# Later transpose fetches and separate last-group slots in attention, and a split fp32r product for the mLSTM numerator

A Trainium2 kernel in Tile, reviewed for correctness before it was run.

## The reference

~~~python
import math
import jax
import jax.numpy as jnp
from jax import lax
import numpy as np
D_MODEL = 2048
BATCH = 1
SEQ = 256
DEPTH = 2
N_MIXERS = 2
ATT_HEADS = 16
ATT_HEAD_DIM = D_MODEL // ATT_HEADS
DILATED_PATTERNS = ((128, 1), (512, 4), (2048, 16))
ATT_BLOCK = 128
LSTM_HEADS = 4
LSTM_V_DIM = D_MODEL // LSTM_HEADS
LSTM_QK_DIM = LSTM_V_DIM // 2
LSTM_QK_WIDTH = LSTM_HEADS * LSTM_QK_DIM
LSTM_IN_WIDTH = 2 * LSTM_QK_WIDTH + 2 * D_MODEL + 2 * LSTM_HEADS
LSTM_CHUNK = 64
LSTM_CONV = 4
FFN_DIM = ((8 * D_MODEL // 3 + 255) // 256) * 256
FFN_CONV = 3
NORM_EPS = 1e-6
kernel_name = 'hybrid_dilated_attn_mlstm_convffn'
def rms_norm(x, g):
    xf = x.astype(jnp.float32)
    y = xf * lax.rsqrt(jnp.mean(xf * xf, axis=-1, keepdims=True) + NORM_EPS)
    return y * g.astype(jnp.float32)
def causal_dwconv(x, w, b):
    K = w.shape[0]
    S = x.shape[1]
    xp = jnp.pad(x, ((0, 0), (K - 1, 0), (0, 0)))
    y = b
    for j in range(K):
        y = y + w[j] * xp[:, j:j + S]
    return y
def dilated_branch(q, k, v, window, dil):
    B, H, S, hd = q.shape
    n_sub = -(-S // dil)
    nb = -(-n_sub // ATT_BLOCK)
    lp = nb * ATT_BLOCK
    pad = lp * dil - S
    def to_blocks(t):
        t = jnp.pad(t, ((0, 0), (0, 0), (0, pad), (0, 0)))
        t = t.reshape(B, H, lp, dil, hd).transpose(0, 1, 3, 2, 4)
        return t.reshape(B, H, dil, nb, ATT_BLOCK, hd)
    def with_prev(t):
        prev = jnp.pad(t[:, :, :, :-1], ((0, 0), (0, 0), (0, 0), (1, 0), (0, 0), (0, 0)))
        return jnp.concatenate([prev, t], axis=4)
    qb = to_blocks(q)
    kb = with_prev(to_blocks(k))
    vb = with_prev(to_blocks(v))
    s = jnp.einsum('bhrnid,bhrnjd->bhrnij', qb, kb)
    i = jnp.arange(ATT_BLOCK)[:, None]
    j = jnp.arange(2 * ATT_BLOCK)[None, :]
    dist = ATT_BLOCK + i - j
    band = (dist >= 0) & (dist <= window // dil)
    has_prev = (jnp.arange(nb) > 0)[:, None, None] | (j >= ATT_BLOCK)[None]
    valid = band[None] & has_prev
    s = jnp.where(valid, s, -jnp.inf)
    mx = jnp.max(s, axis=-1, keepdims=True)
    p = jnp.exp(s - mx)
    den = jnp.sum(p, axis=-1)
    o = jnp.einsum('bhrnij,bhrnjd->bhrnid', p, vb) / den[..., None]
    lse = mx[..., 0] + jnp.log(den)
    o = o.reshape(B, H, dil, lp, hd).transpose(0, 1, 3, 2, 4).reshape(B, H, lp * dil, hd)[:, :, :S]
    lse = lse.reshape(B, H, dil, lp).transpose(0, 1, 3, 2).reshape(B, H, lp * dil)[:, :, :S]
    return o, lse
def dilated_attention(x, norm_g, w_qkv, q_gain, k_gain, w_o):
    B, S, _ = x.shape
    h = rms_norm(x, norm_g).astype(x.dtype)
    z = (h @ w_qkv).reshape(B, S, 3, ATT_HEADS, ATT_HEAD_DIM)
    z = z.astype(jnp.float32).transpose(2, 0, 3, 1, 4)
    q = rms_norm(z[0], q_gain) * (ATT_HEAD_DIM ** -0.5)
    k = rms_norm(z[1], k_gain)
    v = z[2]
    outs = []
    lses = []
    for window, dil in DILATED_PATTERNS:
        o, l = dilated_branch(q, k, v, window, dil)
        outs.append(o)
        lses.append(l)
    wts = jax.nn.softmax(jnp.stack(lses), axis=0)
    o = jnp.einsum('gbhs,gbhsd->bshd', wts, jnp.stack(outs)).reshape(B, S, D_MODEL)
    return o.astype(x.dtype) @ w_o
def mlstm_mixer(x, norm_g, w_in, gate_bias, conv_w, conv_b, head_gain, w_out):
    B, S, _ = x.shape
    H, dk, dv, L = LSTM_HEADS, LSTM_QK_DIM, LSTM_V_DIM, LSTM_CHUNK
    QKW = LSTM_QK_WIDTH
    h = rms_norm(x, norm_g).astype(x.dtype)
    z = h @ w_in
    qk = jax.nn.silu(causal_dwconv(z[..., :2 * QKW], conv_w, conv_b)).astype(jnp.float32)
    q = qk[..., :QKW].reshape(B, S, H, dk).transpose(0, 2, 1, 3)
    k = qk[..., QKW:].reshape(B, S, H, dk).transpose(0, 2, 1, 3) * (dk ** -0.5)
    v = z[..., 2 * QKW:2 * QKW + D_MODEL].astype(jnp.float32).reshape(B, S, H, dv).transpose(0, 2, 1, 3)
    o_gate = jax.nn.sigmoid(z[..., 2 * QKW + D_MODEL:2 * QKW + 2 * D_MODEL].astype(jnp.float32))
    gates = (z[..., 2 * QKW + 2 * D_MODEL:].astype(jnp.float32) + gate_bias.astype(jnp.float32)).transpose(0, 2, 1)
    log_i = gates[:, :H]
    log_f = jax.nn.log_sigmoid(gates[:, H:])
    nc = S // L
    def chunks(t):
        return jnp.moveaxis(t.reshape((B, H, nc, L) + t.shape[3:]), 2, 0)
    causal = jnp.tril(jnp.ones((L, L), dtype=bool))
    def step(carry, inp):
        C, n, m = carry
        qc, kc, vc, lic, lfc = inp
        b = jnp.cumsum(lfc, axis=-1)
        D = jnp.where(causal, b[..., :, None] - b[..., None, :] + lic[..., None, :], -jnp.inf)
        g = b + m[..., None]
        m_t = jnp.maximum(g, jnp.max(D, axis=-1))
        P = jnp.exp(D - m_t[..., None])
        inter = jnp.exp(g - m_t)
        W = P * jnp.einsum('bhld,bhsd->bhls', qc, kc)
        num = inter[..., None] * jnp.einsum('bhld,bhde->bhle', qc, C) + jnp.einsum('bhls,bhse->bhle', W, vc)
        den = inter * jnp.einsum('bhld,bhd->bhl', qc, n) + jnp.sum(W, axis=-1)
        h_c = num / jnp.maximum(jnp.abs(den), jnp.exp(-m_t))[..., None]
        bL = b[..., -1]
        a = bL[..., None] - b + lic
        m_new = jnp.maximum(bL + m, jnp.max(a, axis=-1))
        decay = jnp.exp(bL + m - m_new)
        wts = jnp.exp(a - m_new[..., None])
        C_new = decay[..., None, None] * C + jnp.einsum('bhs,bhsd,bhse->bhde', wts, kc, vc)
        n_new = decay[..., None] * n + jnp.einsum('bhs,bhsd->bhd', wts, kc)
        return (C_new, n_new, m_new), h_c
    init = (jnp.zeros((B, H, dk, dv), jnp.float32), jnp.zeros((B, H, dk), jnp.float32), jnp.zeros((B, H), jnp.float32))
    _, hs = lax.scan(step, init, (chunks(q), chunks(k), chunks(v), chunks(log_i), chunks(log_f)))
    hs = jnp.moveaxis(hs, 0, 2).reshape(B, H, S, dv).transpose(0, 2, 1, 3)
    hs = rms_norm(hs, head_gain.reshape(H, dv)).reshape(B, S, D_MODEL) * o_gate
    return hs.astype(x.dtype) @ w_out
def conv_ffn(x, norm_g, w_up, conv_w, conv_b, w_down):
    h = rms_norm(x, norm_g).astype(x.dtype)
    u = causal_dwconv(h @ w_up, conv_w, conv_b)
    gate = u[..., :FFN_DIM]
    up = u[..., FFN_DIM:]
    return (jax.nn.silu(gate) * up) @ w_down
def setup_inputs(seed: int = 0) -> dict:
    key = jax.random.key(seed)
    ks = jax.random.split(key, 24)
    n_a = (DEPTH + 1) // 2
    n_b = DEPTH // 2
    res = (2 * DEPTH) ** -0.5
    f32 = jnp.float32
    def nrm(k, shape, scale):
        return scale * jax.random.normal(k, shape, f32)
    def gain(k, shape):
        return 1.0 + nrm(k, shape, 0.05)
    def conv_init(k, n, width, ch):
        ident = jnp.zeros((width, ch), f32).at[width - 1].set(1.0)
        return ident[None] + nrm(k, (n, width, ch), 0.3)
    x = jax.random.normal(ks[0], (BATCH, SEQ, D_MODEL), f32)
    lstm_gate_bias = jnp.concatenate([
        nrm(ks[8], (n_b, LSTM_HEADS), 0.1),
        jnp.linspace(3.0, 6.0, LSTM_HEADS, dtype=f32)[None] + nrm(ks[9], (n_b, LSTM_HEADS), 0.1)], axis=1)
    return {
        'x': x,
        'attn_norm': gain(ks[1], (n_a, D_MODEL)),
        'attn_w_qkv': nrm(ks[2], (n_a, D_MODEL, 3 * D_MODEL), D_MODEL ** -0.5),
        'attn_q_gain': gain(ks[3], (n_a, ATT_HEAD_DIM)),
        'attn_k_gain': gain(ks[4], (n_a, ATT_HEAD_DIM)),
        'attn_w_o': nrm(ks[5], (n_a, D_MODEL, D_MODEL), res * D_MODEL ** -0.5),
        'lstm_norm': gain(ks[6], (n_b, D_MODEL)),
        'lstm_w_in': nrm(ks[7], (n_b, D_MODEL, LSTM_IN_WIDTH), D_MODEL ** -0.5),
        'lstm_gate_bias': lstm_gate_bias,
        'lstm_conv_w': conv_init(ks[10], n_b, LSTM_CONV, 2 * LSTM_QK_WIDTH),
        'lstm_conv_b': nrm(ks[11], (n_b, 2 * LSTM_QK_WIDTH), 0.01),
        'lstm_head_gain': gain(ks[12], (n_b, D_MODEL)),
        'lstm_w_out': nrm(ks[13], (n_b, D_MODEL, D_MODEL), res * D_MODEL ** -0.5),
        'ffn_norm': gain(ks[14], (DEPTH, D_MODEL)),
        'ffn_w_up': nrm(ks[15], (DEPTH, D_MODEL, 2 * FFN_DIM), D_MODEL ** -0.5),
        'ffn_conv_w': conv_init(ks[16], DEPTH, FFN_CONV, 2 * FFN_DIM),
        'ffn_conv_b': nrm(ks[17], (DEPTH, 2 * FFN_DIM), 0.01),
        'ffn_w_down': nrm(ks[18], (DEPTH, FFN_DIM, D_MODEL), res * FFN_DIM ** -0.5),
    }
def reference(x, attn_norm, attn_w_qkv, attn_q_gain, attn_k_gain, attn_w_o,
              lstm_norm, lstm_w_in, lstm_gate_bias, lstm_conv_w, lstm_conv_b, lstm_head_gain, lstm_w_out,
              ffn_norm, ffn_w_up, ffn_conv_w, ffn_conv_b, ffn_w_down):
    for i in range(DEPTH):
        j = i // N_MIXERS
        if i % N_MIXERS == 0:
            x = x + dilated_attention(x, attn_norm[j], attn_w_qkv[j], attn_q_gain[j], attn_k_gain[j], attn_w_o[j])
        else:
            x = x + mlstm_mixer(x, lstm_norm[j], lstm_w_in[j], lstm_gate_bias[j], lstm_conv_w[j],
                                lstm_conv_b[j], lstm_head_gain[j], lstm_w_out[j])
        x = x + conv_ffn(x, ffn_norm[i], ffn_w_up[i], ffn_conv_w[i], ffn_conv_b[i], ffn_w_down[i])
    return x
_drawn_inputs = setup_inputs
def setup_inputs(seed=0):
    import zlib
    import numpy as np
    out = dict(_drawn_inputs(seed))
    spreads = {}
    factors = {'attn_norm': 5.086,
     'attn_q_gain': 8.0,
     'attn_k_gain': 8.0,
     'lstm_norm': 2.955,
     'lstm_conv_b': 200.0,
     'lstm_head_gain': 18.24,
     'ffn_conv_b': 8.0,
     'ffn_norm': 3.357}
    for name, (base, spread) in spreads.items():
        noise = np.random.default_rng([zlib.crc32(name.encode()), seed]).standard_normal(out[name].shape)
        drawn = base * np.exp(spread * noise) if base else spread * noise
        out[name] = jnp.asarray(drawn.astype(out[name].dtype))
    for name, factor in factors.items():
        out[name] = (out[name] * factor).astype(out[name].dtype)
    return out
~~~

## The kernel before

This version passed the check below.

~~~python
from contextlib import ExitStack
import numpy as np
import concourse.bass as bass
import concourse.tile as tile
from concourse import mybir
from concourse._compat import with_exitstack
F32 = mybir.dt.float32
F32R = mybir.dt.float32r
AF = mybir.ActivationFunctionType
ALU = mybir.AluOpType
AX = mybir.AxisListType
P = 128
S = 256
D = 2048
KT = D // P
NT = S // P
HEADS = 16
GRP = 4
LH = 4
FFN = 5632
FT = FFN // P
HALF = FT // 2
KH = HALF // 2
CUTS = (0, 6, 11, 17, 22)
EPS = 1e-6
NEG = -1e30
def _layout():
    at, n = {}, 0
    for name, w in (
        ("ident", 128), ("ones", 128), ("upper", 128), ("cnt", 384), ("neg", 384),
        ("g_ffn0", 16), ("g_lstm", 16), ("g_ffn1", 16),
        ("qk_gain", 2), ("gate_bias", 8), ("lconv", 16 * 5), ("fconv0", 88 * 4), ("fconv1", 88 * 4),
    ):
        at[name] = (n, n + w)
        n += w
    return at, n
SM, SMW = _layout()
def _constants():
    c = {}
    c["ident"] = np.eye(P, dtype=np.float32)
    c["ones"] = np.ones((P, P), np.float32)
    c["upper"] = np.triu(np.ones((P, P), np.float32))
    t = np.arange(S)[:, None]
    s = np.arange(S)[None, :]
    caus = t >= s
    cnt = (caus & (t - s <= 128)).astype(np.float32) + (caus & ((t - s) % 4 == 0)) + (caus & ((t - s) % 16 == 0))
    cnt = cnt.astype(np.float32)
    c["cnt"] = np.concatenate([cnt[:P, :P], cnt[P:, :]], axis=1)
    c["neg"] = np.where(c["cnt"] > 0, 0.0, NEG).astype(np.float32)
    m = np.where(s.T <= t.T, 0.0, NEG).astype(np.float32)
    negT = np.concatenate([m[:P, :], m[P:, P:]], axis=1)
    sel = np.zeros((P, LH, P), np.float32)
    for h in range(LH):
        sel[h, h, :] = -1.0
    return c, negT, sel.reshape(P, LH * P)
@with_exitstack
def hybrid_kernel(ctx: ExitStack, tc: tile.TileContext, x, small, negT, sel, g_attn, gain, w_qkv, w_o, w_gates, w_qk, w_vo,
                  w_out, w_up, w_down, out):
    nc = tc.nc
    PSUM = bass.MemoryType.PSUM
    const = ctx.enter_context(tc.tile_pool(name="const", bufs=1))
    wpool = ctx.enter_context(tc.tile_pool(name="wpool", bufs=2))
    work = ctx.enter_context(tc.tile_pool(name="work", bufs=2))
    psum = ctx.enter_context(tc.tile_pool(name="psum", bufs=4, space=PSUM))
    dram = ctx.enter_context(tc.tile_pool(name="dram", bufs=2, space=bass.MemoryType.DRAM))
    PART = 1024
    parts = []
    after = {}
    before = {}
    def unit(src, cols, fns):
        hold = {}
        for i, (n, f) in enumerate(zip(cols, fns)):
            parts.append((src, sum(cols), sum(cols[:i]), n, hold, f))
        return len(parts) - 1
    def load_split(in_parts, src, total, lo, n, hold, _):
        if lo == 0:
            hold["w"] = wpool.tile([P, 2048], F32, name="wst", tag="wst", bufs=4)
        if in_parts:
            nc.sync.dma_start(hold["w"][:, lo:lo + n], src[:, lo:lo + n])
        elif lo == 0:
            nc.sync.dma_start(hold["w"][:, :total], src)
        w = hold["w"][:, lo:lo + n]
        wh = wpool.tile([P, PART], F32R, name="wh", tag="wh", bufs=3)
        nc.scalar.activation(wh[:, :n], w, AF.Copy)
        wl = wpool.tile([P, PART], F32R, name="wl", tag="wl", bufs=3)
        nc.vector.tensor_tensor(wl[:, :n], w, wh[:, :n].bitcast(F32), op=ALU.subtract)
        return wh, wl
    def at(j, f):
        after.setdefault(j, []).append(f)
    xall = const.tile([P, KT, S], F32, name="xT")
    xT = [xall[:, k] for k in range(KT)]
    sm = const.tile([P, SMW], F32, name="sm")
    ga = const.tile([P, KT], F32, name="ga")
    def C(name):
        if name == "g_attn":
            return ga
        a, b = SM[name]
        return sm[:, a:b]
    ident = C("ident")
    ones = C("ones")
    def prep(k, gname):
        g = C(gname)[:, k:k + 1]
        xs = work.tile([P, 2 * S], F32R, name=f"xs{k}", tag=f"xs{k}", bufs=1)
        nc.scalar.activation(xs[:, :S], xT[k], AF.Copy, scale=g)
        nc.vector.scalar_tensor_tensor(xs[:, S:], xT[k], g, xs[:, :S].bitcast(F32),
                                       op0=ALU.mult, op1=ALU.subtract)
        return xs
    def square(k, first, sq_acc):
        if first:
            nc.scalar.activation(sq_acc, xT[k], AF.Square)
        else:
            sq = work.tile([P, S], F32, name="sq", tag="sq")
            nc.scalar.activation(sq, xT[k], AF.Square)
            nc.vector.tensor_tensor(sq_acc, sq_acc, sq, op=ALU.add)
    def inv_rms(dst, src, n):
        m = work.tile([P, 16], F32, name="ir", tag="ir")
        k = src.shape[-1]
        nc.vector.tensor_scalar(m[:, :k], src, 1.0 / n, EPS, op0=ALU.mult, op1=ALU.add)
        nc.gpsimd.tensor_tensor(dst, m[:, :k], mhalf[:, :k], op=ALU.pow)
    mhalf = const.tile([P, 16], F32, name="mhalf")
    nc.vector.memset(mhalf, -0.5)
    def col_factor(sq_acc):
        pss = psum.tile([P, 512], F32, name="pss", tag="m")
        for tt in range(NT):
            nc.tensor.matmul(pss[:, 2 * tt:2 * tt + 2], sq_acc[:, tt * P:(tt + 1) * P], ones[:, :2],
                             start=True, stop=True)
        col = work.tile([P, 4], F32, name="rcol", tag="rcol")
        inv_rms(col, pss[:, :4], D)
        st["col"] = col
    def row_factor():
        prow = psum.tile([P, 512], F32, name="prow", tag="m")
        for tt in range(NT):
            dg = work.tile([P, P], F32, name="dg", tag="dg")
            nc.vector.tensor_scalar(dg, ident, st["col"][:, 2 * tt:2 * tt + 1], None, op0=ALU.mult)
            nc.tensor.matmul(prow[:, tt * P:(tt + 1) * P], ones, dg, start=True, stop=True)
        r = work.tile([P, S], F32, name="rrow", tag="rrow", bufs=1)
        nc.scalar.activation(r, prow[:, :S], AF.Copy)
        st["row"] = r
    def mm_t(acc, wh, wl, base, ks, xs, first, last, turn=False):
        n = len(ks)
        def wide():
            for i, k in enumerate(ks):
                nc.tensor.matmul(acc, wh[:, (base + i) * P:(base + i + 1) * P], xs[k],
                                 start=first and i == 0, stop=last and i == n - 1)
        def narrow():
            for i, k in enumerate(ks):
                nc.tensor.matmul(acc[:, :S], wl[:, (base + i) * P:(base + i + 1) * P], xs[k][:, :S],
                                 start=False, stop=False)
        for step in ((narrow, wide) if last or turn else (wide, narrow)):
            step()
    def mm_b(accs, wh, wl, ks, xs, first, last, n=512):
        for xp, w in ((0, wh), (S, wh), (0, wl)):
            for i, k in enumerate(ks):
                for tt in range(NT):
                    nc.tensor.matmul(accs[tt], xs[k][:, xp + tt * P:xp + (tt + 1) * P], w[:, i * n:(i + 1) * n],
                                     start=first and xp == 0 and w is wh and i == 0,
                                     stop=last and w is wl and i == len(ks) - 1)
    def t_unit(src, ks, operand, post, split=None):
        ks = list(ks)
        cut = (len(ks) + 1) // 2
        hold = {}
        def mm(wh, wl, p):
            if p == 0:
                hold["a"] = acc_tile("acct")
            mine = ks[:cut] if p == 0 else ks[cut:]
            base = 0
            if split and split[0] in mine:
                base = mine.index(split[0])
                mm_t(hold["a"], wh, wl, 0, mine[:base], operand(), p == 0, False)
                split[1]()
            mm_t(hold["a"], wh, wl, base, mine[base:], operand(), p == 0 and base == 0, p == 1)
            if p == 1:
                post(hold["a"])
        return unit(src, (cut * P, (len(ks) - cut) * P),
                    [lambda wh, wl, p=p: mm(wh, wl, p) for p in range(2)])
    def acc_tile(name):
        return psum.tile([P, 512], F32, name=name, tag="acc")
    def add_halves(acc, name):
        t = work.tile([P, S], F32, name="ev", tag="ev")
        nc.scalar.activation(t, acc[:, S:], AF.Copy)
        z = work.tile([P, S], F32, name=name, tag="z", bufs=3)
        nc.vector.tensor_tensor(z, acc[:, :S], t, op=ALU.add)
        return z
    def residual(acc, k):
        nc.vector.tensor_tensor(xT[k], acc[:, :S], xT[k], op=ALU.add)
        nc.vector.tensor_tensor(xT[k], acc[:, S:], xT[k], op=ALU.add)
    def turn_blocks(srcs, tag, bufs):
        n = len(srcs)
        m = srcs[0].shape[-1] // P
        run = m * n * 32
        t = work.tile([P, 4, m, n, 32], F32, name="tb", tag=tag, bufs=bufs)
        for u, src in enumerate(srcs):
            nc.vector.transpose(t[:, :, :, u].rearrange("p j m r -> p m j r"),
                                src.rearrange("p (m j r) -> p m j r", m=m, j=4))
        d = dram.tile([4, 32, 4, run], F32, name=f"d{run}", tag=f"d{run}")
        for i in range(4):
            nc.gpsimd.dma_start(d[:, :, i].rearrange("j c x -> c j x"),
                                t[32 * i:32 * (i + 1)].rearrange("p j m n r -> p j (m n r)"))
        return d
    def fetch_blocks(d, dst):
        nc.gpsimd.dma_start(dst, d.rearrange("j c i x -> (j c) (i x)"))
    st = {}
    def start_attn():
        acc = work.tile([P, S], F32, name="sqacc", tag="sqacc", bufs=1)
        st["xs"] = []
        def stage(p):
            if p == 0:
                nc.scalar.dma_start(ga, g_attn)
            if p < 8:
                nc.sync.dma_start(xall[:, 2 * p:2 * p + 2], x[:, 2 * p:2 * p + 2, :])
            if p == 9:
                nc.sync.dma_start(sm, small)
        def operands(p):
            if p < 8:
                st["xs"] += [prep(k, "g_attn") for k in (2 * p, 2 * p + 1)]
            elif p < 12:
                for k in range(4 * p - 32, 4 * p - 28):
                    square(k, k == 0, acc)
        for p in range(12):
            before[p] = lambda p=p: (stage(p), operands(p))
        at(11, lambda: col_factor(acc))
    def b_chunk(src, xs_of, post):
        hold = {}
        def mm(wh, wl, q):
            if q == 0:
                hold["a"] = [acc_tile(f"accb{tt}") for tt in range(NT)]
            mm_b(hold["a"], wh, wl, (2 * q, 2 * q + 1), xs_of(), q == 0, q == 7)
            if q == 7:
                post(hold["a"])
        for q in range(4):
            j = unit(src[q], (1024, 1024), [lambda wh, wl, q=q, i=i: mm(wh, wl, 2 * q + i) for i in range(2)])
        return j
    qkT, PT, SMX = {}, {}, {}
    def qk_post(which, g):
        def post(accs):
            col = st["col"]
            ss = work.tile([P, 8], F32, name="ss", tag="ss")
            junk = work.tile([P, P], F32, name="junk", tag="junk")
            raw = work.tile([P, NT, 512], F32, name="raw", tag="tok", bufs=4)
            for tt in range(NT):
                r = col[:, 2 * tt:2 * tt + 1]
                nc.scalar.activation(raw[:, tt], accs[tt], AF.Copy, scale=r)
                for a in range(GRP):
                    nc.scalar.activation(junk, raw[:, tt, a * P:(a + 1) * P], AF.Square,
                                         accum_out=ss[:, tt * GRP + a:tt * GRP + a + 1])
            f = work.tile([P, 8], F32, name="qf", tag="qf")
            inv_rms(f, ss, P)
            if which == 0:
                nc.vector.tensor_scalar(f, f, float(P) ** -0.5, None, op0=ALU.mult)
            for tt in range(NT):
                for a in range(GRP):
                    z = raw[:, tt, a * P:(a + 1) * P]
                    nc.vector.tensor_scalar(z, z, f[:, tt * GRP + a:tt * GRP + a + 1], None, op0=ALU.mult)
            st["raw", which, g] = raw
        return post
    def qk_turn(which, g):
        raw = st.pop(("raw", which, g))
        d = turn_blocks([raw[:, tt] for tt in range(NT)], "tok", 4)
        t = work.tile([P, 1024], F32, name="td", tag="tok", bufs=4)
        fetch_blocks(d, t)
        st["td", which, g] = t
    def qk_take(which, g):
        v = st.pop(("td", which, g)).rearrange("p (i m r) -> p m i r", i=4, r=32)
        for a in range(0, GRP, 2):
            slot = ((0, 1, 20), (2, 3, 21))[which][(g * 2 + a // 2) % 3]
            t = work.tile([P, 512], F32, name=f"qkT{which}", tag=f"hid{slot}", bufs=1)
            nc.scalar.activation(t.rearrange("p (m i r) -> p m i r", m=4, i=4), v[:, 2 * a:2 * a + 4], AF.Copy,
                                 scale=C("qk_gain")[:, which:which + 1])
            for b in range(2):
                qkT[which, g * GRP + a + b] = t[:, b * S:(b + 1) * S]
    def scores(h):
        q, k = qkT.pop((0, h)), qkT.pop((1, h))
        ps = psum.tile([P, 512], F32, name="psc", tag="m")
        nc.tensor.matmul(ps[:, :P], q[:, :P], k[:, :P], start=True, stop=True)
        nc.tensor.matmul(ps[:, P:3 * P], q[:, P:], k, start=True, stop=True)
        sc = work.tile([P, 384], F32, name="sc", tag="z", bufs=3)
        nc.vector.tensor_tensor(sc, ps[:, :384], C("neg"), op=ALU.add)
        mx = work.tile([P, 4], F32, name="mx", tag="mx")
        den = work.tile([P, 4], F32, name="den", tag="den")
        e = work.tile([P, 384], F32, name="e", tag="y", bufs=3)
        p = work.tile([P, 384], F32, name="p", tag="sg", bufs=4)
        for tt, sl in ((0, slice(0, P)), (1, slice(P, 3 * P))):
            nc.vector.tensor_reduce(mx[:, tt:tt + 1], sc[:, sl], axis=AX.X, op=ALU.max)
        nc.vector.tensor_scalar(mx[:, 2:4], mx[:, 0:2], -1.0, None, op0=ALU.mult)
        for tt, sl in ((0, slice(0, P)), (1, slice(P, 3 * P))):
            nc.scalar.activation(e[:, sl], sc[:, sl], AF.Exp, bias=mx[:, 2 + tt:3 + tt])
            nc.vector.scalar_tensor_tensor(p[:, sl], e[:, sl], 1.0, C("cnt")[:, sl], op0=ALU.mult,
                                           op1=ALU.mult, accum_out=den[:, tt:tt + 1])
        nc.vector.reciprocal(den[:, 2:4], den[:, 0:2])
        for tt, sl in ((0, slice(0, P)), (1, slice(P, 3 * P))):
            nc.vector.tensor_scalar(p[:, sl], p[:, sl], den[:, 2 + tt:3 + tt], None, op0=ALU.mult)
        SMX[h] = p
    def p_turn(h):
        d = turn_blocks([SMX.pop(h)], "y", 3)
        t = work.tile([P, 384], F32, name=f"PT{h}", tag=f"hid{h + 4}", bufs=1)
        fetch_blocks(d, t)
        PT[h] = t.rearrange("p (i b r) -> p b i r", i=4, r=32)
    def v_post(g):
        def post(accs):
            v = work.tile([P, NT, 512], F32, name="vsb", tag="tok", bufs=4)
            for tt in range(NT):
                r = st["col"][:, 2 * tt:2 * tt + 1]
                if tt == 0:
                    nc.scalar.activation(v[:, tt], accs[tt], AF.Copy, scale=r)
                else:
                    nc.vector.tensor_scalar(v[:, tt], accs[tt], r, None, op0=ALU.mult)
            st["v", g] = v
        return post
    def hid_tile(k):
        return work.tile([P, 2 * S], F32R, name=f"hid{k}", tag=f"hid{k}", bufs=1)
    def pv(h):
        v = st["v", h // GRP]
        a = (h % GRP) * P
        t = PT.pop(h)
        po = psum.tile([P, 512], F32, name="po", tag="m")
        nc.tensor.matmul(po[:, :P], v[:, 0, a:a + P], t[:, 0], start=True, stop=True)
        nc.tensor.matmul(po[:, P:S], v[:, 0, a:a + P], t[:, 1], start=True, stop=False)
        nc.tensor.matmul(po[:, P:S], v[:, 1, a:a + P], t[:, 2], start=False, stop=True)
        o = hid_tile(h)
        nc.scalar.activation(o[:, :S], po[:, :S], AF.Copy)
        nc.vector.tensor_tensor(o[:, S:], po[:, :S], o[:, :S].bitcast(F32), op=ALU.subtract)
        HID[h] = o
    HID = {}
    def attn_units():
        for c in range(8):
            g, which = c // 2, c % 2
            post = qk_post(which, g)
            if c == 0:
                j = b_chunk([w_qkv[c, q] for q in range(4)], lambda: st["xs"], lambda accs: st.update(first=accs))
                at(12, lambda post=post: post(st.pop("first")))
                at(j + 8, lambda: qk_turn(0, 0))
                at(j + 13, lambda: qk_take(0, 0))
            else:
                j = b_chunk([w_qkv[c, q] for q in range(4)], lambda: st["xs"], post)
                at(j + 4, lambda which=which, g=g: qk_turn(which, g))
                at(j + 9, lambda which=which, g=g: qk_take(which, g))
            if which == 1:
                for a in range(GRP):
                    at(j + 10 + 2 * a, lambda h=g * GRP + a: scores(h))
                    at(j + 14 + 2 * a, lambda h=g * GRP + a: p_turn(h))
        for g in range(4):
            j = b_chunk([w_qkv[8 + g, q] for q in range(4)], lambda: st["xs"], v_post(g))
            if g < 3:
                for a in range(GRP):
                    at(j + 2 + a, lambda h=g * GRP + a: pv(h))
    def out_units(w, split_at, late, done):
        for n in range(KT):
            def post(acc, n=n):
                residual(acc, n)
                done(n)
            t_unit(w[n], range(KT), lambda: HID, post, (split_at, late) if n == 0 else None)
    def next_prep(gname, row, tag):
        def done(n):
            if n == 0:
                st["sq"] = work.tile([P, S], F32, name="sqacc", tag="sqacc", bufs=1)
                st["nxs"] = []
            st["nxs"].append(prep(n, gname))
            square(n, n == 0, st["sq"])
            if n == KT - 1:
                st["xs"] = st["nxs"]
        return done
    waiting = []
    def staged(first, post):
        if first:
            col_factor(st["sq"])
            waiting.append(post)
            return
        if waiting:
            row_factor()
            waiting.pop()()
        post()
    def conv_evac(acc, name, cname, idx, taps):
        z = add_halves(acc, name + "z")
        nc.vector.tensor_tensor(z, z, st["row"], op=ALU.mult)
        y = work.tile([P, S], F32, name=name + "y", tag="y", bufs=3)
        c = C(cname)
        b = idx * (taps + 1)
        nc.scalar.activation(y, z, AF.Identity, bias=c[:, b + taps:b + taps + 1],
                             scale=c[:, b + taps - 1:b + taps])
        for d in range(1, taps):
            w = c[:, b + taps - 1 - d:b + taps - d]
            nc.vector.scalar_tensor_tensor(y[:, d:], z[:, :S - d], w, y[:, d:], op0=ALU.mult, op1=ALU.add)
        return y
    def ffn_units(layer, done):
        fc = f"fconv{layer}"
        for half in range(2):
            for i in range(HALF):
                for s in range(2):
                    def post(acc, i=i, s=s, half=half):
                        y = conv_evac(acc, "gu"[s], fc, 2 * (half * HALF + i) + s, 3)
                        if s == 0:
                            g = work.tile([P, S], F32, name="sg", tag="sg", bufs=4)
                            nc.scalar.activation(g, y, AF.Silu)
                            st["sg"] = g
                        else:
                            pr = work.tile([P, S], F32, name="pr", tag="pr")
                            nc.vector.tensor_tensor(pr, st["sg"], y, op=ALU.mult)
                            o = hid_tile(i)
                            nc.scalar.activation(o[:, :S], pr, AF.Copy)
                            nc.vector.tensor_tensor(o[:, S:], pr, o[:, :S].bitcast(F32), op=ALU.subtract)
                            HID[i] = o
                    t_unit(w_up[layer, half * HALF + i, s], range(KT), lambda: st["xs"],
                           lambda acc, post=post, f=not (half or i or s): staged(f, lambda: post(acc)))
            for n in range(KT):
                hold = {}
                def mm(wh, wl, p, n=n, half=half, hold=hold):
                    if p == 0:
                        hold["a"] = acc_tile("acct")
                    ks = range(CUTS[p], CUTS[p + 1])
                    mm_t(hold["a"], wh, wl, 0, ks, HID, p == 0, p == 3, p == 1)
                    if p == 3:
                        residual(hold["a"], n)
                        if half == 1:
                            done(n)
                for q in range(2):
                    cols = [(CUTS[2 * q + i + 1] - CUTS[2 * q + i]) * P for i in range(2)]
                    unit(w_down[layer, half, n, q], cols,
                         [lambda wh, wl, p=2 * q + i, mm=mm: mm(wh, wl, p) for i in range(2)])
    LQ, LW, LV = {}, {}, {}
    def gates():
        wst = work.tile([P, KT, 8], F32, name="gw", tag="gw", bufs=1)
        nc.sync.dma_start(wst, w_gates)
        w = work.tile([P, KT, 16], F32R, name="gws", tag="gws", bufs=1)
        nc.scalar.activation(w[:, :, :8], wst, AF.Copy)
        nc.vector.tensor_tensor(w[:, :, 8:], wst, w[:, :, :8].bitcast(F32), op=ALU.subtract)
        st["gw"] = w
    def gate_product():
        xs = st["xs"]
        pg = psum.tile([P, 512], F32, name="pg", tag="m")
        for k in range(KT):
            nc.tensor.matmul(pg[:16], st["gw"][:, k], xs[k], start=k == 0, stop=k == KT - 1)
        st["sel"] = work.tile([P, LH * P], F32R, name="sel", tag="hid21", bufs=1)
        nc.gpsimd.dma_start(st["sel"], sel)
        st["negT"] = work.tile([P, 384], F32, name="negT", tag="hid20", bufs=1)
        nc.sync.dma_start(st["negT"], negT)
        g = work.tile([16, 2, S], F32, name="gT", tag="hid15", bufs=1)
        nc.scalar.activation(g.rearrange("p a b -> p (a b)"), pg[:16], AF.Copy)
        st["gT"] = g
    def gate_logs():
        pt = psum.tile([P, 512], F32, name="pgt", tag="m")
        for tt in range(NT):
            for a in range(2):
                c = (2 * tt + a) * 16
                nc.tensor.transpose(pt[:, c:c + 16], st["gT"][:, a, tt * P:(tt + 1) * P], ident[:16, :16])
        g = work.tile([P, NT, 8], F32, name="gg", tag="gg", bufs=1)
        nc.vector.tensor_reduce(g, pt[:, :64].rearrange("p (t a c) -> p t c a", t=NT, a=4), axis=AX.X, op=ALU.add)
        for tt in range(NT):
            nc.vector.scalar_tensor_tensor(g[:, tt], g[:, tt], st["col"][:, 2 * tt:2 * tt + 1], C("gate_bias"),
                                           op0=ALU.mult, op1=ALU.add)
        li, fp = g[:, :, 0:LH], g[:, :, LH:]
        lf = work.tile([P, NT, LH], F32, name="lf", tag="lf", bufs=1)
        t = work.tile([P, NT, LH], F32, name="lt", tag="lt", bufs=1)
        nc.scalar.activation(t, fp, AF.Abs)
        nc.scalar.activation(t, t, AF.Exp, scale=-1.0)
        nc.scalar.activation(t, t, AF.Ln, bias=ones[:, 0:1])
        nc.vector.tensor_scalar(lf, fp, 0.0, None, op0=ALU.min)
        nc.vector.tensor_tensor(lf, lf, t, op=ALU.subtract)
        st["gl"] = li, lf
    def gate_sums():
        li, lf = st["gl"]
        pf = psum.tile([P, 512], F32, name="pf", tag="m")
        up = C("upper")
        nc.tensor.matmul(pf[:, 0:4], up, lf[:, 0], start=True, stop=True)
        nc.tensor.matmul(pf[:, 4:8], ones, lf[:, 0], start=True, stop=False)
        nc.tensor.matmul(pf[:, 4:8], up, lf[:, 1], start=False, stop=True)
        F = work.tile([P, NT, LH], F32, name="Fc", tag="Fc", bufs=1)
        nc.vector.tensor_copy(F, pf[:, :8].rearrange("p (a b) -> p a b", a=NT))
        c = work.tile([P, NT, LH], F32, name="cc", tag="cc", bufs=1)
        nc.vector.tensor_tensor(c, li, F, op=ALU.subtract)
        st["gF"] = F, c
    def gate_max():
        F, c = st["gF"]
        pc = psum.tile([P, 512], F32, name="pc", tag="m")
        for tt in range(NT):
            nc.tensor.transpose(pc[:LH, tt * P:(tt + 1) * P], c[:, tt], ident)
        ab = [work.tile([LH, S], F32, name=f"cm{i}", tag=("hid14", "hid11")[i], bufs=1) for i in range(2)]
        nc.vector.tensor_scalar(ab[0], pc[:LH, :S], 0.0, None, op0=ALU.max)
        d, cur = 1, 0
        while d < S:
            a, b = ab[cur], ab[1 - cur]
            nc.vector.tensor_copy(b[:, :d], a[:, :d])
            nc.vector.tensor_tensor(b[:, d:], a[:, d:], a[:, :S - d], op=ALU.max)
            cur, d = 1 - cur, 2 * d
        st["gM"] = ab[cur]
    def gate_split():
        M = st["gM"]
        m2 = work.tile([LH, 2, S], F32R, name="m2", tag="hid15", bufs=1)
        nc.scalar.activation(m2[:, 0], M, AF.Copy)
        nc.vector.tensor_tensor(m2[:, 1], M, m2[:, 0].bitcast(F32), op=ALU.subtract)
        st["m2"] = m2
    def gate_weights(h):
        (F, c), M, m2 = st["gF"], st["gM"], st["m2"]
        pm = psum.tile([P, 512], F32, name="pm", tag="m")
        for i in range(2):
            nc.tensor.matmul(pm[:, :S], st["sel"][:LH, h * P:(h + 1) * P], m2[:, i], start=i == 0, stop=i == 1)
        ar = work.tile([P, 384], F32, name=f"ar{h}", tag=f"hid{16 + h}", bufs=1)
        nc.vector.tensor_tensor(ar[:, :S], pm[:, :S], st["negT"][:, :S], op=ALU.add)
        nc.vector.tensor_tensor(ar[:, S:], pm[:, P:S], st["negT"][:, S:], op=ALU.add)
        for tt, sl in ((0, slice(0, S)), (1, slice(S, 384))):
            nc.scalar.activation(ar[:, sl], ar[:, sl], AF.Exp, bias=c[:, tt, h:h + 1])
        st.setdefault("E", []).append(ar)
        if h < LH - 1:
            return
        pmc = psum.tile([P, 512], F32, name="pmc", tag="m")
        for tt in range(NT):
            nc.tensor.transpose(pmc[:, tt * LH:(tt + 1) * LH], M[:, tt * P:(tt + 1) * P], ident[:LH, :LH])
        en = work.tile([P, NT, LH], F32, name="en", tag="en", bufs=1)
        nc.vector.tensor_tensor(en, pmc[:, :8].rearrange("p (a b) -> p a b", a=NT), F, op=ALU.add)
        nc.scalar.activation(en, en, AF.Exp, scale=-1.0)
        st["en"] = en
    def lstm_w(h):
        ps = psum.tile([P, 512], F32, name="pls", tag="m")
        for i in range(2):
            q, k = LQ[0, h, i], LQ[1, h, i]
            nc.tensor.matmul(ps[:, :S], k[:, :P], q, start=i == 0, stop=i == 1)
        for i in range(2):
            q, k = LQ[0, h, i], LQ[1, h, i]
            nc.tensor.matmul(ps[:, S:384], k[:, P:], q[:, P:], start=i == 0, stop=i == 1)
        w = st["E"][h]
        nc.vector.scalar_tensor_tensor(w, ps[:, :384], 1.0 / 16.0, w, op0=ALU.mult, op1=ALU.mult)
        LW[h] = w
        gb = work.tile([P, 512], F32, name="gainb", tag="gainb")
        nc.sync.dma_start(gb, bass.AP(tensor=gain.tensor, offset=gain.offset + h * 512, ap=[[0, P], [1, 512]]))
        st["gain", h] = gb
    def lstm_num(h):
        w, v = LW[h], LV[h]
        pd = psum.tile([P, 512], F32, name="pd", tag="m")
        pn = [psum.tile([P, 512], F32, name=f"pn{tt}", tag="m") for tt in range(NT)]
        blk = {(0, 0): w[:, :P], (0, 1): w[:, P:S], (1, 1): w[:, S:384]}
        for tt in range(NT):
            for s in range(tt + 1):
                nc.tensor.matmul(pn[tt], blk[s, tt], v[:, s], start=s == 0, stop=s == tt)
                nc.tensor.matmul(pd[:, 2 * tt:2 * tt + 2], blk[s, tt], ones[:, :2], start=s == 0, stop=s == tt)
        num = work.tile([P, NT, 512], F32, name="num", tag="tok", bufs=4)
        ss = work.tile([P, 2], F32, name="lss", tag="lss")
        dn = work.tile([P, 4], F32, name="ldn", tag="ldn")
        for tt in range(NT):
            nc.scalar.activation(num[:, tt], pn[tt], AF.Square, accum_out=ss[:, tt:tt + 1])
            nc.scalar.activation(num[:, tt], pn[tt], AF.Copy)
        d4 = pd[:, :4].rearrange("p (a b) -> p a b", b=2)
        dd = dn.rearrange("p (a b) -> p a b", b=2)
        nc.scalar.activation(dd, d4, AF.Abs)
        nc.vector.tensor_tensor(dn[:, 0:2], dd[:, :, 0], st["en"][:, :, h], op=ALU.max)
        nc.vector.reciprocal(dn[:, 2:4], dn[:, 0:2])
        nc.vector.tensor_tensor(ss, ss, dn[:, 2:4], op=ALU.mult)
        nc.vector.tensor_tensor(ss, ss, dn[:, 2:4], op=ALU.mult)
        f = work.tile([P, 2], F32, name="lf2", tag="lf2")
        inv_rms(f, ss, 512)
        nc.vector.tensor_tensor(f, f, dn[:, 2:4], op=ALU.mult)
        for tt in range(NT):
            nc.vector.scalar_tensor_tensor(num[:, tt], num[:, tt], f[:, tt:tt + 1],
                                           st["gain", h], op0=ALU.mult, op1=ALU.mult)
        st["num", h] = num
    def lv_post(h):
        def post(accs):
            v = work.tile([P, NT, 512], F32, name="vsb", tag="tok", bufs=4)
            for tt in range(NT):
                r = st["col"][:, 2 * tt:2 * tt + 1]
                if tt == 0:
                    nc.scalar.activation(v[:, tt], accs[tt], AF.Copy, scale=r)
                else:
                    nc.vector.tensor_scalar(v[:, tt], accs[tt], r, None, op0=ALU.mult)
            LV[h] = v
        return post
    def lo_post(h):
        def post(accs):
            o = work.tile([P, NT, 512], F32, name="osb", tag="tok", bufs=4)
            num = st["num", h]
            for tt in range(NT):
                nc.scalar.activation(o[:, tt], accs[tt], AF.Sigmoid, scale=st["col"][:, 2 * tt:2 * tt + 1])
                nc.vector.tensor_tensor(o[:, tt], o[:, tt], num[:, tt], op=ALU.mult)
            st["hs", h] = o
        return post
    def hs_transpose(h):
        o = st.pop(("hs", h))
        for a in range(4):
            pt = psum.tile([P, 512], F32, name="pth", tag="m")
            for tt in range(NT):
                nc.tensor.transpose(pt[:, tt * P:(tt + 1) * P], o[:, tt, a * P:(a + 1) * P], ident)
            t = hid_tile(4 * h + a)
            nc.scalar.activation(t[:, :S], pt[:, :S], AF.Copy)
            nc.vector.tensor_tensor(t[:, S:], pt[:, :S], t[:, :S].bitcast(F32), op=ALU.subtract)
            HID[4 * h + a] = t
    def hs_turn(h):
        o = st.pop(("hs", h))
        d = turn_blocks([o[:, tt] for tt in range(NT)], "tok", 4)
        t = work.tile([P, 1024], F32, name="td", tag="tok", bufs=4)
        fetch_blocks(d, t)
        st["td", h] = t
    def hs_take(h):
        v = st.pop(("td", h)).rearrange("p (i a t r) -> p a t i r", i=4, a=4, r=32)
        for a in range(4):
            t = hid_tile(4 * h + a)
            hi = t[:, :S].rearrange("p (t i r) -> p t i r", t=NT, i=4)
            nc.scalar.activation(hi, v[:, a], AF.Copy)
            nc.vector.tensor_tensor(t[:, S:].rearrange("p (t i r) -> p t i r", t=NT, i=4), v[:, a], hi.bitcast(F32),
                                    op=ALU.subtract)
            HID[4 * h + a] = t
    def lstm_units():
        for n in range(KT):
            which, h, i = n // 8, (n % 8) // 2, n % 2
            def post(acc, n=n, which=which, h=h, i=i):
                y = conv_evac(acc, "g", "lconv", n, 4)
                t = work.tile([P, S], F32, name=f"lq{n}", tag=f"hid{4 * h + 2 * which + i}", bufs=1)
                nc.scalar.activation(t, y, AF.Silu)
                LQ[which, h, i] = t
            side = {0: gate_product, 2: gate_logs, 4: gate_sums, 6: gate_max, 8: gate_split,
                    **{9 + h: lambda h=h: gate_weights(h) for h in range(LH)}}.get(n)
            def finish(acc, post=post, n=n, side=side):
                staged(n == 0, lambda: post(acc))
                if side:
                    side()
            t_unit(w_qk[n], range(KT), lambda: st["xs"], finish)
        for h in range(LH):
            j = b_chunk([w_vo[h, 0, q] for q in range(4)], lambda: st["xs"], lv_post(h))
            at(j - 5, lambda h=h: lstm_w(h))
            at(j + 2, lambda h=h: lstm_num(h))
            j = b_chunk([w_vo[h, 1, q] for q in range(4)], lambda: st["xs"], lo_post(h))
            if h < LH - 1:
                at(j + 2, lambda h=h: hs_turn(h))
                at(j + 7, lambda h=h: hs_take(h))
    zr = work.tile([P, 512], F32R, name="zr", tag="pr")
    nc.vector.memset(zr.bitcast(F32), 0.0)
    pz = psum.tile([P, 512], F32, name="pz", tag="m")
    for _ in range(16):
        nc.tensor.matmul(pz, zr[:, :P], zr, start=True, stop=True)
    attn_units()
    out_units(w_o, 12, lambda: [pv(h) for h in range(12, 16)], next_prep("g_ffn0", True, "a"))
    ffn_units(0, next_prep("g_lstm", True, "b"))
    lstm_units()
    out_units(w_out, 12, lambda: hs_transpose(3), next_prep("g_ffn1", True, "c"))
    def store(n):
        nc.scalar.dma_start(out[:, n, :], xT[n])
    ffn_units(1, store)
    start_attn()
    before[40] = gates
    AHEAD = 2
    ready = {}
    for j in range(len(parts) + AHEAD):
        if j < len(parts):
            before.get(j, lambda: None)()
            ready[j] = load_split(j < 4, *parts[j])
        i = j - AHEAD
        if i >= 0:
            for f in after.get(i, []):
                f()
            parts[i][-1](*ready.pop(i))
def _tiles(w, kts, n):
    K, N = w.shape
    a = w.reshape(K // (kts * P), kts, P, N // n, n)
    return np.ascontiguousarray(a.transpose(3, 0, 2, 1, 4)).reshape(N // n, K // (kts * P), P, kts * n)
def kernel(**inputs):
    import concourse.bacc as _bacc
    from concourse.bass_utils import run_bass_kernel_spmd as _run
    I = {k: np.asarray(v) for k, v in inputs.items()}
    def chan(v):
        return v.reshape(-1, P).T
    small = np.empty((P, SMW), np.float32)
    def put(name, a):
        lo, hi = SM[name]
        small[:, lo:hi] = a
    consts, negT, sel = _constants()
    for name, a in consts.items():
        put(name, a)
    put("g_ffn0", chan(I["ffn_norm"][0]))
    put("g_ffn1", chan(I["ffn_norm"][1]))
    put("g_lstm", chan(I["lstm_norm"][0]))
    put("qk_gain", np.stack([I["attn_q_gain"][0], I["attn_k_gain"][0]], axis=1))
    put("gate_bias", np.broadcast_to(I["lstm_gate_bias"][0], (P, 8)))
    lc = np.concatenate([I["lstm_conv_w"][0], I["lstm_conv_b"][0][None]], axis=0)
    put("lconv", lc.reshape(5, 16, P).transpose(2, 1, 0).reshape(P, -1))
    for layer in range(2):
        fc = np.concatenate([I["ffn_conv_w"][layer], I["ffn_conv_b"][layer][None]], axis=0)
        put(f"fconv{layer}", fc.reshape(4, 2, FT, P).transpose(3, 2, 1, 0).reshape(P, -1))
    w_qkv = I["attn_w_qkv"][0]
    order = [c for g in range(4) for c in (g, 4 + g)] + [8 + g for g in range(4)]
    w_qkv = _tiles(w_qkv, 4, 512)[order]
    w_in = I["lstm_w_in"][0]
    qk = _tiles(w_in[:, :2048], KT, P)[:, 0]
    vo = _tiles(w_in[:, 2048:6144], 4, 512).reshape(2, LH, 4, P, 2048).transpose(1, 0, 2, 3, 4)
    up = np.stack([_tiles(w, KT, P)[:, 0].reshape(2, FT, P, 2048).transpose(1, 0, 2, 3) for w in I["ffn_w_up"]])
    down = np.stack([_tiles(w, KH, P).reshape(KT, 2, 2, P, KH * P).transpose(1, 0, 2, 3, 4) for w in I["ffn_w_down"]])
    arrays = {
        "x": np.ascontiguousarray(I["x"][0].T.reshape(KT, P, S).transpose(1, 0, 2)),
        "small": small,
        "negT": negT,
        "sel": sel,
        "g_attn": np.ascontiguousarray(chan(I["attn_norm"][0])),
        "gain": np.ascontiguousarray(I["lstm_head_gain"][0]),
        "w_qkv": np.ascontiguousarray(w_qkv),
        "w_o": _tiles(I["attn_w_o"][0], KT, P)[:, 0],
        "w_gates": np.ascontiguousarray(w_in[:, 6144:].reshape(KT, P, 8).transpose(1, 0, 2)),
        "w_qk": qk,
        "w_vo": np.ascontiguousarray(vo),
        "w_out": _tiles(I["lstm_w_out"][0], KT, P)[:, 0],
        "w_up": np.ascontiguousarray(up),
        "w_down": np.ascontiguousarray(down),
    }
    nc = _bacc.Bacc("TRN2", target_bir_lowering=False, num_devices=1)
    args = {}
    feed = {}
    for name, a in arrays.items():
        feed[f"in_{name}"] = np.ascontiguousarray(a)
        args[name] = nc.dram_tensor(f"in_{name}", a.shape, F32, kind="ExternalInput").ap()
    args["out"] = nc.dram_tensor("out_0", (P, KT, S), F32, kind="ExternalOutput").ap()
    with tile.TileContext(nc) as tc:
        hybrid_kernel(tc, **args)
    r = _run(nc, [feed], core_ids=[0])
    o = r.results[0]["out_0"]
    return np.ascontiguousarray(np.asarray(o).transpose(1, 0, 2).reshape(D, S).T).reshape(1, S, D)
~~~

## The change

The change gives the DRAM round trips that transpose q, k and the mLSTM outputs more time to land by consuming their results several weight parts later. The last attention head group keeps its q and k in `hid16` to `hid19`, so the first `pv` outputs need not wait for late scores, and its four score steps run back to back. In the mLSTM the weight block and v are each split into a rounded fp32r part and a residual. The numerator then becomes three fast fp32r products instead of one fp32 product, while the denominator stays in fp32.

~~~diff
--- before.py
+++ after.py
@@ -261,9 +261,9 @@
         st["td", which, g] = t
     def qk_take(which, g):
         v = st.pop(("td", which, g)).rearrange("p (i m r) -> p m i r", i=4, r=32)
         for a in range(0, GRP, 2):
-            slot = ((0, 1, 20), (2, 3, 21))[which][(g * 2 + a // 2) % 3]
+            slot = ((0, 1, 20), (2, 3, 21))[which][(g * 2 + a // 2) % 3] if g < 3 else 16 + 2 * which + a // 2
             t = work.tile([P, 512], F32, name=f"qkT{which}", tag=f"hid{slot}", bufs=1)
             nc.scalar.activation(t.rearrange("p (m i r) -> p m i r", m=4, i=4), v[:, 2 * a:2 * a + 4], AF.Copy,
                                  scale=C("qk_gain")[:, which:which + 1])
             for b in range(2):
@@ -328,17 +328,18 @@
             if c == 0:
                 j = b_chunk([w_qkv[c, q] for q in range(4)], lambda: st["xs"], lambda accs: st.update(first=accs))
                 at(12, lambda post=post: post(st.pop("first")))
                 at(j + 8, lambda: qk_turn(0, 0))
-                at(j + 13, lambda: qk_take(0, 0))
+                at(j + 17, lambda: qk_take(0, 0))
             else:
                 j = b_chunk([w_qkv[c, q] for q in range(4)], lambda: st["xs"], post)
                 at(j + 4, lambda which=which, g=g: qk_turn(which, g))
-                at(j + 9, lambda which=which, g=g: qk_take(which, g))
+                at(j + 13, lambda which=which, g=g: qk_take(which, g))
             if which == 1:
+                step = 2 if g < 3 else 1
                 for a in range(GRP):
-                    at(j + 10 + 2 * a, lambda h=g * GRP + a: scores(h))
-                    at(j + 14 + 2 * a, lambda h=g * GRP + a: p_turn(h))
+                    at(j + 14 + step * a, lambda h=g * GRP + a: scores(h))
+                    at(j + 18 + step * a, lambda h=g * GRP + a: p_turn(h))
         for g in range(4):
             j = b_chunk([w_qkv[8 + g, q] for q in range(4)], lambda: st["xs"], v_post(g))
             if g < 3:
                 for a in range(GRP):
@@ -517,21 +518,29 @@
             q, k = LQ[0, h, i], LQ[1, h, i]
             nc.tensor.matmul(ps[:, S:384], k[:, P:], q[:, P:], start=i == 0, stop=i == 1)
         w = st["E"][h]
         nc.vector.scalar_tensor_tensor(w, ps[:, :384], 1.0 / 16.0, w, op0=ALU.mult, op1=ALU.mult)
-        LW[h] = w
+        hi = work.tile([P, 384], F32R, name="lwh", tag="z", bufs=3)
+        nc.scalar.activation(hi, w, AF.Copy)
+        lo = work.tile([P, 384], F32R, name="lwl", tag="y", bufs=3)
+        nc.vector.tensor_tensor(lo, w, hi.bitcast(F32), op=ALU.subtract)
+        LW[h] = w, hi, lo
         gb = work.tile([P, 512], F32, name="gainb", tag="gainb")
         nc.sync.dma_start(gb, bass.AP(tensor=gain.tensor, offset=gain.offset + h * 512, ap=[[0, P], [1, 512]]))
         st["gain", h] = gb
     def lstm_num(h):
-        w, v = LW[h], LV[h]
+        (w, wh, wl), (vh, vl) = LW[h], LV[h]
         pd = psum.tile([P, 512], F32, name="pd", tag="m")
         pn = [psum.tile([P, 512], F32, name=f"pn{tt}", tag="m") for tt in range(NT)]
-        blk = {(0, 0): w[:, :P], (0, 1): w[:, P:S], (1, 1): w[:, S:384]}
+        blk = {(0, 0): slice(0, P), (0, 1): slice(P, S), (1, 1): slice(S, 384)}
         for tt in range(NT):
             for s in range(tt + 1):
-                nc.tensor.matmul(pn[tt], blk[s, tt], v[:, s], start=s == 0, stop=s == tt)
-                nc.tensor.matmul(pd[:, 2 * tt:2 * tt + 2], blk[s, tt], ones[:, :2], start=s == 0, stop=s == tt)
+                b = blk[s, tt]
+                for i, (a, v) in enumerate(((wh, vh), (wh, vl), (wl, vh))):
+                    nc.tensor.matmul(pn[tt], a[:, b], v[:, s], start=s == 0 and i == 0, stop=s == tt and i == 2)
+        for tt in range(NT):
+            for s in range(tt + 1):
+                nc.tensor.matmul(pd[:, 2 * tt:2 * tt + 2], w[:, blk[s, tt]], ones[:, :2], start=s == 0, stop=s == tt)
         num = work.tile([P, NT, 512], F32, name="num", tag="tok", bufs=4)
         ss = work.tile([P, 2], F32, name="lss", tag="lss")
         dn = work.tile([P, 4], F32, name="ldn", tag="ldn")
         for tt in range(NT):
@@ -552,16 +561,15 @@
                                            st["gain", h], op0=ALU.mult, op1=ALU.mult)
         st["num", h] = num
     def lv_post(h):
         def post(accs):
-            v = work.tile([P, NT, 512], F32, name="vsb", tag="tok", bufs=4)
+            hi, lo = [work.tile([P, NT, 512], F32R, name=n, tag="tok", bufs=4) for n in ("vh", "vl")]
             for tt in range(NT):
                 r = st["col"][:, 2 * tt:2 * tt + 1]
-                if tt == 0:
-                    nc.scalar.activation(v[:, tt], accs[tt], AF.Copy, scale=r)
-                else:
-                    nc.vector.tensor_scalar(v[:, tt], accs[tt], r, None, op0=ALU.mult)
-            LV[h] = v
+                nc.scalar.activation(hi[:, tt], accs[tt], AF.Copy, scale=r)
+                nc.vector.scalar_tensor_tensor(lo[:, tt], accs[tt], r, hi[:, tt].bitcast(F32),
+                                               op0=ALU.mult, op1=ALU.subtract)
+            LV[h] = hi, lo
         return post
     def lo_post(h):
         def post(accs):
             o = work.tile([P, NT, 512], F32, name="osb", tag="tok", bufs=4)
@@ -617,9 +625,9 @@
             at(j + 2, lambda h=h: lstm_num(h))
             j = b_chunk([w_vo[h, 1, q] for q in range(4)], lambda: st["xs"], lo_post(h))
             if h < LH - 1:
                 at(j + 2, lambda h=h: hs_turn(h))
-                at(j + 7, lambda h=h: hs_take(h))
+                at(j + 10, lambda h=h: hs_take(h))
     zr = work.tile([P, 512], F32R, name="zr", tag="pr")
     nc.vector.memset(zr.bitcast(F32), 0.0)
     pz = psum.tile([P, 512], F32, name="pz", tag="m")
     for _ in range(16):
~~~

## The check

The check is the build for the chip, then a run in the instruction-level simulator with its race detector on. The run must end, and the outputs must be finite and agree with the reference within bounds. The ways it can end:

A. it passes
B. a data race: two accesses to the same memory (SBUF, PSUM or DRAM) that nothing orders, a PSUM bank conflict among them
C. a semaphore race: a wait that different increments can meet, or an increment or clear that is not ordered with a wait and can change what the wait sees
D. deadlock or hang: instructions wait on each other for ever, whether the build finds the cycle, the simulator stops, or the run times out
E. NaN or inf turns up in an output or on the way
F. wrong values: finite, but they differ from the reference by more than the check allows
G. a read of memory that was never written or still holds another tile's data, or an access out of bounds
H. the build refuses the kernel: no space, an operand or instruction that the hardware rules do not allow, or a check of the builder such as low-precision accumulation
I. the chip stops the program with an error

## The review, before the run

The main risk is slot reuse, because most of the diff moves readers later or adds tiles to fixed tags. Each chunk is 8 parts. Hooks for part i run before that part's product.

**Attention `tok` (4 slots).** Chunk c writes `raw` at j, `tb` and `td` at j+4, and now reads `td` at j+13. At j+12 the tiles in use are td_c, raw_{c+1}, tb_{c+1} and td_{c+1}, four for four slots. The earlier raw_c and tb_c are already free. Chunk 0 is special: raw2 is written at part 23 and `qk_take(0, 0)` runs at 24. raw1 was freed by the turn at 19, and that take does not depend on raw2, so there is no cycle. The v tile at 71 follows the take at 68, and those at 79, 87 and 95 follow both takes, at 68 and 76.

**`hid` slots for group 3.** q goes to `hid16` and `hid17` at part 68, k to `hid18` and `hid19` at 76.
- Their only other attention tenants are PT12 to PT15 (`hid{h + 4}`), fetched at 81 to 84.
- `scores(12..15)` run at 77 to 80, so every q/k reader precedes the first of these fetches.
- Scores do not depend on those fetches, so single-slot reuse has no cycle.
- `pv(0..3)` at 73 to 76 take `hid0` to `hid3`, whose last q/k readers are scores 7 and 9 at parts 51 and 63.
- Groups 0 to 2 still rotate safely. For example `hid20` is refilled at 52 after `scores(5)` at 47.

**`sg`, `y`, `z` and DRAM under step 1.** p12 to p15 occupy all four `sg` slots. `p_turn(11)` was at 71, and `p_turn(12)` frees one at 81. In `y`, all four `e` tiles precede the four `tb` tiles. For its `hid16` slot the PT12 fetch needs only scores 12 and 13. `pv(12..15)` run inside part 97, after the last `p_turn` at 84.

**LSTM `tok`, the place that deserves least trust.** `lv_post` now takes two slots. The write order is vh0, vl0, num0, osb0, tb0, td0, vh1, vl1, num1, osb1.
- tb0 and td0 use the slots of vh0 and vl0, free after the numerator products.
- vh1 follows num0, which is read in `lo_post(0)`. vl1 follows osb0, which is read by the turn.
- num1 follows tb0.
- osb1 needs td0. `hs_take(0)` is at j2+10 and `lo_post(1)` at j2+16.

`hs_take(h)` and `lstm_num(h+1)` share a hook index. The take is registered first, and neither blocks the other. For h=2 the take still precedes `out_units`.

**`lwh`/`lwl` in `z`/`y`.** They live from j-5 to j+2. The last conv user finished at j-8, and the next comes in FFN 1. Their 384 columns match `sc` and `e`, so no tag grows and SBUF use is unchanged.

**PSUM.** pn0, pn1 and pd are separate banks. Each pn starts only at `s == 0 and i == 0` and stops at the last term. In pd, the second start comes after columns 0:2 are complete. The Trainium skill's "PSUM — Partial Sum Buffer" says a start clears bits, not data, so that result survives. In `lv_post`, the VectorE read of `accs[tt]` needs `hi` from ScalarE, so the two reads of the bank are ordered.

**Operands.** Both numerator operands are F32R and are written by instructions with F32R output, as in `load_split` and `prep`. `scalar_tensor_tensor` has only one PSUM tensor input. Both halves of vh and vl, and all 384 columns of hi and lo, are written before use.

**Numerics.** wh·vh + wh·vl + wl·vh drops only wl·vl, as `mm_b` already does. `hi` and `lo` come from the same `accs * r`. Masked weights are exact zeros. `pd` still uses fp32 `w`.

**Python.** The conditional in `slot`, the tuple unpacking and the default lambda arguments evaluate as meant.

A 91%, B 1%, C 0.5%, D 3%, E 0.5%, F 2%, G 0.5%, H 1%, I 0.5%.

Forecast: A

## The result

The version passed the check. It also gave the right result on a Trainium2 chip.

## An earlier try

An earlier version of this change deadlocked:

~~~text
DeadlockException: Deadlock detected!
Tile gainb_12476 (needed by I-12477, InstDMACopy from kernel.py::528) is waiting for a slot of tag 'gainb' (without tag= or offset=, a tile's tag is its name) of pool 'work' (bufs=2); all of that tag's slots are held by gainb_11778, gainb_12121.
Tile hid0_2143 (needed by I-2144, InstActivation from kernel.py::320) is waiting for a slot of tag 'hid0' (without tag= or offset=, a tile's tag is its name) of pool 'work' (bufs=1); all of that tag's slots are held by qkT0_2028.
Tile hid1_2168 (needed by I-2169, InstActivation from kernel.py::320) is waiting for a slot of tag 'hid1' (without tag= or offset=, a tile's tag is its name) of pool 'work' (bufs=1); all of that tag's slots are held by qkT0_2030.
Tile qkT1_2212 (needed by I-2213, InstActivation from kernel.py::267) is waiting for a slot of tag 'hid2' of pool 'work' (bufs=1); all of that tag's slots are held by hid2_2191.
Tile hid3_2220 (needed by I-2221, InstActivation from kernel.py::320) is waiting for a slot of tag 'hid3' (without tag= or offset=, a tile's tag is its name) of pool 'work' (bufs=1); all of that tag's slots are held by qkT1_2214.
[cut]
~~~

From that version to this one:

~~~diff
--- before.py
+++ after.py
@@ -262,7 +262,7 @@
     def qk_take(which, g):
         v = st.pop(("td", which, g)).rearrange("p (i m r) -> p m i r", i=4, r=32)
         for a in range(0, GRP, 2):
-            slot = ((0, 1, 20), (2, 3, 21))[which][(g * 2 + a // 2) % 3]
+            slot = ((0, 1, 20), (2, 3, 21))[which][(g * 2 + a // 2) % 3] if g < 3 else 16 + 2 * which + a // 2
             t = work.tile([P, 512], F32, name=f"qkT{which}", tag=f"hid{slot}", bufs=1)
             nc.scalar.activation(t.rearrange("p (m i r) -> p m i r", m=4, i=4), v[:, 2 * a:2 * a + 4], AF.Copy,
                                  scale=C("qk_gain")[:, which:which + 1])
~~~

## Which parts matter

Each of these was run through the same check:

- the change without its part at lines 521 to 521 (from `LW[h] = w`) of the kernel before: was refused by the build ("ValueError: too many values to unpack (expected 3) /   line 711, in kernel: hybrid_kernel(tc, **args) /   line 650, in hybrid_kernel: f()")
- the change without its part at lines 556 to 621 (from `v = work.tile([P, NT, 512], F32, name="vsb", tag="tok", bufs=4)`) of the kernel before: was refused by the build ("ValueError: too many values to unpack (expected 2) /   line 716, in kernel: hybrid_kernel(tc, **args) /   line 655, in hybrid_kernel: f()")

## Why

The place with the least margin is the conditional in `slot`, and the earlier try decides it. That try differed only in lacking `if g < 3 else 16 + 2 * which + a // 2`, and it deadlocked.

**Without the conditional.** Group 3 would get `(g * 2 + a // 2) % 3` = 0 and 1, so q goes to `hid0` and `hid1`, k to `hid2` and `hid3`. A b_chunk takes 8 parts, so chunk 6 ends at part 55, chunk 7 at 63 and the first v chunk at 71. In code order:
- part 68: the q take writes `hid0` and `hid1`;
- parts 73 to 75: `pv(0)`, `pv(1)`, `pv(2)` write `hid0`, `hid1`, `hid2`;
- part 76: the k take writes `hid2`, then `hid3`; its hook is registered before that of `pv(3)`, which then writes `hid3`;
- parts 77 to 80: `scores(12)` to `scores(15)`.

At `hid0` the q tile comes first and holds, and `pv(0)` comes later and waits for `scores(12)` and `scores(13)`. Those need the first k tile. At `hid2`, `pv(2)`'s output comes first and holds, and that k tile comes later and waits. The output is released only after the `w_o` products that read it. Each of those accumulates after a product on `pv(0)`'s output, which waits at `hid0`. The cycle closes.

The tool lines fit: `hid0_2143` behind `qkT0_2028`, and `qkT1_2212` behind `hid2_2191`. The waits on `hid1`, `hid3` and `gainb` hang on this cycle. With the old delay, the k take ran at 72, before `pv(2)`, so the same slots worked.

**With the conditional.** q and k of group 3 go to `hid16` to `hid19`. Their next tenants, `PT12` to `PT15`, are fetched at 81 to 84. All readers are scores at 77 to 80, which need none of those fetches. `hid0` to `hid3` were last read by scores 7 and 9, at 51 and 63, before `pv(0)` at 73. Moving the takes alone past part 77 would stop the build instead of reordering the slot, because `scores(12)` pops its q and k from `qkT` there while the kernel is traced (not run).

**`tok`, four slots.** In attention, part j+12 uses `td` of chunk c plus `raw`, `tb` and `td` of chunk c+1, four tiles for four slots. In the mLSTM, vh, vl, num and osb fill four. The round trip reuses those of vh and vl, free after `lstm_num`. The next vh and vl take those of num and osb.

**Numerator.** `start=s == 0 and i == 0` opens each bank once and `stop=s == tt and i == 2` closes it. With `start=s == 0` alone, each of the first three products would ask to restart the sum (not run). In `lv_post`, hi and lo come from the same `accs[tt]` times r. Of the four partial products, `lstm_num` leaves out the one of the two residuals; the residuals are themselves stored as F32R. The denominator keeps `w` in fp32.

**`lwh` and `lwl`.** They use `z` and `y` from j-5 to j+2, after the last conv unit (at j-8 for the first head, further back for the others) and before the next FFN.

**What the evidence does not settle.** The two runs with a part left out stop on unpacking errors. They show that `lstm_num` needs both new tuples, and nothing about slots or numbers. The `step` of 1 and `hs_take` at `j + 10` have no decisive run of their own. No error size and no timing is shown.

## On a chip

The version also gave the right result on a Trainium2 chip, so the split fp32r product and the new waits hold there for the run made. How many chip runs were made, the size of the error and whether the longer delays save time rest on nothing shown.

## The review in hindsight

The forecast of A was right. The step that decided it was the count for group 3: takes at 68 and 76, scores at 77 to 80, the first `PT12` fetch at 81, and `pv(0..3)` at 73 to 76 over tiles last read at 51 and 63. Those part numbers are the ones that explain the earlier deadlock.

One flaw is real. The review named the LSTM `tok` order as the place that deserves least trust, while the conditional in `slot` was what kept the build from a cycle. It checked the new slots and did not work out what the old ones would do under the later takes. The k take at 76 falls after `pv(2)` at 75, where it used to run at 72. Seen so, the new slots are a condition for the longer delay; the stated purpose, that `pv` outputs need not wait for late scores, is too weak.

A smaller one: "osb1 needs td0" is stricter than the code. The slots of vh1 and vl1 are also free by then, since `lstm_num(1)` runs at part j2+10 and `lo_post(1)` at j2+16.

## What to carry to other kernels

When a reader or a copy is moved later to hide a DMA, list for each of its single-slot tags every tenant in code order, before and after the move. A tile that slips behind a long-lived output in the same slot can close a cycle, as the k take did when it moved from part 72 to 76. For the slot chosen instead, check that the earlier tenant's readers and this tile's own readers come first in code order, and that none of them needs anything that waits for the next tenant of the slot. When one product becomes several that accumulate into one PSUM output, check that start is set on the first of all its terms and on none of the others.
